# A change to a kernel

A Trainium2 kernel in Tile. Each change is traced through the code before it is run; then its result is given, and at the end why.

## The inputs

From the reference program:

~~~python
D_MODEL = 1024
BATCH = 1
SEQ = 256
DEPTH = 1
CHUNK = 64
GLA_HEADS = 4
GLA_DK = 64
GLA_DV = 128
GLA_GATE_RANK = 16
GLA_TAU = 16.0
ATT_HEADS = 8
ATT_DH = 64
IDX_HEADS = 8
IDX_DH = 32
TOPK_MAX = 256
Q_BLOCK = CHUNK
REL_BUCKETS = 32
REL_MAX_DIST = 128
N_GROUPS = 4
EXPERTS_PER_GROUP = 8
N_EXPERTS = N_GROUPS * EXPERTS_PER_GROUP
EXPERT_TOPK = 2
D_EXPERT = 128
EPS = 1e-6
GLA_QK_W = GLA_HEADS * GLA_DK
GLA_V_W = GLA_HEADS * GLA_DV
ATT_W = ATT_HEADS * ATT_DH
IDX_Q_W = IDX_HEADS * IDX_DH
SPLITS = (GLA_QK_W, GLA_QK_W, GLA_V_W, GLA_V_W, GLA_GATE_RANK, ATT_W, ATT_W, ATT_W, IDX_Q_W, IDX_DH, IDX_HEADS, D_MODEL, D_MODEL)
D_IN = 2 * GLA_QK_W + 2 * GLA_V_W + GLA_GATE_RANK + 3 * ATT_W + IDX_Q_W + IDX_DH + IDX_HEADS + 2 * D_MODEL
HEAD_DIM = 64
N_HEADS_FOX = 8
N_HEADS_DIL = 8
D_FOX = N_HEADS_FOX * HEAD_DIM
D_DIL = N_HEADS_DIL * HEAD_DIM
D_MIX = D_FOX + D_DIL
D_PROJ = 3 * D_FOX + 3 * D_DIL + N_HEADS_FOX
BLOCK = 128
ROPE_THETA = 10000.0
NEG = -1e30
def setup_inputs(seed=0):
    out = dict(first_inputs(seed))
    for name, value in second_inputs(seed + 1).items():
        if name != "x":
            out[name + "_2"] = value
    return out
def setup_inputs(seed=0):
    import zlib
    import numpy as np
    out = dict(_drawn_inputs(seed))
    spreads = {}
    factors = {'g_gla': 3.052,
     'g_q': 8.0,
     'g_k': 4.145,
     'b_re': 8.0,
     'q_norm_fox_2': 4.034,
     'q_norm_dil_2': 3.678,
     'k_norm_dil_2': 3.412,
     'out_norm_fox_2': 10.774,
     'out_norm_dil_2': 11.099,
     'b_router_group_2': 15.439,
     'b_router_expert_2': 27.009,
     'norm_ffn_2': 5.396}
    for name, (base, spread) in spreads.items():
        noise = np.random.default_rng([zlib.crc32(name.encode()), seed]).standard_normal(out[name].shape)
        drawn = base * np.exp(spread * noise) if base else spread * noise
        out[name] = jnp.asarray(drawn.astype(out[name].dtype))
    for name, factor in factors.items():
        out[name] = (out[name] * factor).astype(out[name].dtype)
    return out
~~~

## The kernel

This version passes the check below. Parts that the changes do not touch are left out, as marked.

~~~python
import math
from collections import deque
from contextlib import ExitStack
import ml_dtypes
import numpy as np
import concourse.bass as bass
import concourse.tile as tile
from concourse import mybir
from concourse._compat import with_exitstack
F32 = mybir.dt.float32
F32R = mybir.dt.float32r
BF16 = mybir.dt.bfloat16
# ... lines 13 to 17 left out
P = 128
T = 256
NT = 2
D = 1024
EPS = 1e-6
NEG = -1e30
CAP = 32
# ... lines 25 to 28 left out
WCOLS = 4096
# ... lines 30 to 36 left out
        self.at, self.parts, self.n = {}, [], 0
# ... lines 38 to 42 left out
        self.at[name] = (self.n, a.shape[1])
# ... lines 44 to 49 left out
def t5_bucket(rel):
    half, exact = 16, 8
# ... lines 52 to 61 left out
    def feat(name, shape=(8, P)):
# ... lines 63 to 82 left out
    same = (i[:, None] // 64) == (i[None, :] // 64)
# ... lines 84 to 122 left out
def two_blocks(ctx: ExitStack, tc: tile.TileContext, A: dict, at: dict, out: bass.AP):
    nc = tc.nc
    const = ctx.enter_context(tc.tile_pool(name="const", bufs=1))
    more = ExitStack()
    stream_a = ctx.enter_context(tc.tile_pool(name="stream_a", bufs=1))
    psum = ctx.enter_context(tc.tile_pool(name="psum", bufs=1, space=PSUM))
    slots = deque([(stream_a, N_STREAM)] * N_STREAM)
# ... lines 130 to 132 left out
        for _ in range(n):
            slots.insert(where, (pool, n))
    def keep_stream(where):
        pool = ctx.enter_context(tc.tile_pool(name="stream_k", bufs=1))
# ... lines 137 to 152 left out
    def open_phase(name, level="outer"):
        close_phase(level)
        pools[level] = stacks[level].enter_context(tc.tile_pool(name=name, bufs=1, side="right"))
    def bank(name="ps", bufs=4):
        return psum.tile([P, 512], F32, name=name, tag=name, bufs=bufs)
    def acc():
        return bank("acc", 4)
    def wtile(shape, dt=F32, *, tag, bufs, level=None):
        pool = const if level == "const" else pools[level or "outer"]
        return pool.tile(shape, dt, name=tag, tag=tag, bufs=bufs)
    def t4(shape, dt=F32):
        return wtile(shape, dt, tag="b4", bufs=b4[0], level="mid")
    def t5(shape, dt=F32):
        return wtile(shape, dt, tag="b5", bufs=2, level="misc")
    X = const.tile([P, NT, D], F32, name="X")
    packs = {}
    def load_pack(name, level="const"):
# ... lines 170 to 174 left out
    for tt in range(NT):
# ... lines 176 to 187 left out
    ident = con("ident")
# ... lines 189 to 195 left out
        ps = acc()
        for _ in range(n):
# ... lines 198 to 203 left out
    def wload(src, off, nk, n, step=8):
# ... lines 205 to 212 left out
    def split(v):
        n = 1
        for c in v.shape[1:]:
            n *= c
        r = []
        for tag in ("whi", "wlo"):
            t = wtile([P, 512], F32R, tag=tag, bufs=4)[:, :n]
            r.append(t if len(v.shape) == 2 else t.rearrange("p (k n) -> p k n", n=v.shape[2]))
# ... lines 221 to 223 left out
        with tc.high_priority(offset=SPLIT_AHEAD):
            turn[1] = nc.scalar.activation(r[0], v, AF.Copy)
# ... lines 226 to 235 left out
    def tok(tt):
        return slice(tt * P, (tt + 1) * P)
    def gemm_tok(ws, hT, accs, then=None):
        for k in range(8):
# ... lines 240 to 242 left out
            for w, ac in zip(ws, accs):
                wh, wl = split(w[:, k, :])
                products([(ac[tt][:, :w.shape[2]], [h[:, k, tok(tt)] for h in hT], (wh, wl), False, k == 0, k == 7, {})
                          for tt in range(NT)])
    def gemm_feat(w, hT, accs):
        for k in range(8):
            wh, wl = split(w[:, k, :])
            sl = [slice(b * P, (b + 1) * P) for b in range(4)]
            products([(accs[b // 2][:, (b % 2) * T:(b % 2 + 1) * T], (wh[:, sl[b]], wl[:, sl[b]]),
                       [h[:, k, :] for h in hT], True, k == 0 and b % 2 == 0, k == 7, {"skip_group_check": True})
                      for b in range(4)])
    def project(src, c0, ns, hT, then=None, step=8):
        ws = [wload(src, 8 * (c0 + sum(ns[:i])), 8, n, step) for i, n in enumerate(ns)]
        ac = [[acc() for _ in range(NT)] for _ in ns]
        gemm_tok(ws, hT, ac, then)
# ... lines 258 to 264 stand in the diff
        nc.vector.tensor_mul(t, y, y)
        nc.vector.tensor_mul(t, t, v)
        nc.vector.tensor_scalar(t, t, -0.5, 1.5, op0=OP.mult, op1=OP.add)
        nc.vector.tensor_mul(y, y, t)
        return y
    def token_rstd(r):
        ss = wtile([P, 2, NT], tag="ss", bufs=2)
        for c in range(2):
            for tt in range(NT):
                junk = wtile([P, 512], tag="sq", bufs=2, level="const")
                nc.scalar.activation(junk, X[:, tt, c * 512:(c + 1) * 512], AF.Square, accum_out=ss[:, c, tt:tt + 1])
        nc.vector.tensor_add(ss[:, 0], ss[:, 0], ss[:, 1])
        r.append(rsqrt_mean(ss[:, 0], NT, 1.0 / D))
    def to_feat(g):
        hi = wtile([P, 8, T], F32R, tag="aT_hi", bufs=1, level="inner")
        lo = wtile([P, 8, T], F32R, tag="aT_lo", bufs=1, level="inner")
        for kp in range(0, 8, 2):
            ps = bank()
            for tt in range(NT):
                for kk in range(2):
                    nc.tensor.transpose(ps[:, kk * T + tt * P:kk * T + (tt + 1) * P],
                                        X[:, tt, (kp + kk) * P:(kp + kk + 1) * P], ident)
            for kk in range(2):
                k = kp + kk
                s = ps[:, kk * T:(kk + 1) * T]
                nc.scalar.activation(hi[:, k, :], s, AF.Copy, scale=g[:, k:k + 1])
# ... lines 291 to 293 left out
    def scaled(dst, src, s):
        nc.scalar.activation(dst, src, AF.Copy, scale=s)
    def head_norm(ps2, rstd):
        q = t4([P, NT, 512])
        ss = wtile([P, NT, 8], tag="hss", bufs=2)
        for tt in range(NT):
            sq = wtile([P, 512], tag="sq", bufs=2, level="const")
            nc.scalar.activation(sq, ps2[tt], AF.Square, scale=rstd[:, tt:tt + 1])
            nc.vector.reduce_sum(ss[:, tt, :], sq.rearrange("p (h d) -> p h d", h=8), axis=AX.X)
        rs = rsqrt_mean(ss.rearrange("p t h -> p (t h)"), 16, 1.0 / 64)
        for tt in range(NT):
# ... lines 305 to 325 left out
        ps = bank()
# ... lines 327 to 342 left out
    def scores(tt, qT, kT, add_psum, add_sbuf, expo):
# ... lines 344 to 347 left out
        for prs in groups:
# ... lines 349 to 360 left out
            for r in range(2):
                if add_sbuf is not None:
                    add_sbuf(prob[:, r], pv[r], prs, r, tt, Kn)
                    nc.vector.reduce_max(mx[:, :, r], prob[:, r], axis=AX.X)
                else:
                    nc.vector.reduce_max(mx[:, :, r], pv[r], axis=AX.X)
            bias = expo(mx.rearrange("p n r -> p (n r)"), tt, 2 * prs[0], 2 * n)
            for s, pair in enumerate(prs):
                for r in range(2):
# ... lines 370 to 373 left out
                    done.append((h, prob, r, s))
        return tt, done, sm
    def values(scored, v):
        tt, done, sm = scored
# ... lines 378 to 380 left out
        o = bank()
        for b in range(0, len(todo), 4):
            ps = bank()
            for q, ((h, prob, r, s), kt) in enumerate(todo[b:b + 4]):
                nc.tensor.transpose(ps[:, q * P:(q + 1) * P], prob[:, r, s, tok(kt)], ident)
            pT = wtile([P, 512], tag="pT", bufs=2, level="const")
            if b % 8:
                nc.scalar.activation(pT, ps, AF.Copy)
            else:
                nc.vector.tensor_copy(pT, ps)
            for q, ((h, prob, r, s), kt) in enumerate(todo[b:b + 4]):
                nc.tensor.matmul(o[:, h * 64:(h + 1) * 64], pT[:, q * P:(q + 1) * P],
                                 v[:, kt, h * 64:(h + 1) * 64], start=kt == 0, stop=kt == tt)
        on = wtile([P, 512], tag="on", bufs=2, level="const")
        nc.vector.tensor_mul(on.rearrange("p (h d) -> p h d", h=8), o.rearrange("p (h d) -> p h d", h=8),
                             rc[:, :, None].to_broadcast([P, 8, 64]))
        return on
# ... lines 398 to 401 left out
    class Route:
        def __init__(self, g, wr, fast):
            self.fast = fast
            self.w = wtile([P, 8, 36], tag="wrg", bufs=1)
            nc.sync.dma_start(self.w.rearrange("p k n -> p (k n)"), A[wr])
            self.g = con(g)
            self.ss = wtile([P, 2, NT], tag="rss", bufs=1, level="const")
# ... lines 409 to 416 stand in the diff
                tc.keep_in_program_order(
                    nc.gpsimd.tensor_mul(self.w, self.w, self.g[:, :, None].to_broadcast([P, 8, 36])))
            xs = X[:, tt, c * 512:(c + 1) * 512]
            ps = bank()
            for k in range(4):
                nc.tensor.transpose(ps[:, k * P:(k + 1) * P], xs[:, k * P:(k + 1) * P], ident)
            h = wtile([P, 512], tag="pT", bufs=2, level="const")
            nc.vector.tensor_copy(h, ps)
            junk = wtile([P, 512], tag="sq", bufs=2, level="const")
            nc.scalar.activation(junk, xs, AF.Square, accum_out=self.ss[:, c, tt:tt + 1])
            for k in range(4):
# ... lines 428 to 437 stand in the diff
    r_ = []
    w = wload(w_in, 8 * IDX, 8, IDX_W, 2)
    load_pack("m1", "misc")
    ek = t4([P, A["ek"].shape[1]])
    packs["ek"] = ek
    nc.sync.dma_start(ek, A["ek"])
    load_pack("ck")
    before_b = const.tile([P, P], BF16, name="before_b")
    causal_b = const.tile([P, P], BF16, name="causal_b")
    relT = wtile([P, 512], tag="sq", bufs=2, level="const")
    dram = ctx.enter_context(tc.tile_pool(name="scratch", bufs=1, space=bass.MemoryType.DRAM))
    rel_d = dram.tile([8, 512], F32, name="rel_d")
    relB = wtile([P, 8, T], tag="relB", bufs=1, level="misc")
    a2 = [acc(), acc()]
# ... lines 452 to 454 left out
    ki = wtile([P, NT, 4, 32], tag="ki", bufs=1, level="misc")
    wi = wtile([P, NT, 8], tag="wi", bufs=1, level="misc")
    for tt in range(NT):
# ... lines 458 to 462 left out
    for tt in range(NT):
        ps = bank()
        for j in range(2):
            nc.tensor.transpose(ps[:, j * P:(j + 1) * P], qi[:, tt, j * P:(j + 1) * P], ident)
        nc.tensor.transpose(ps[:, 2 * P:3 * P], ki[:, tt].rearrange("p a d -> p (a d)"), ident)
        nc.scalar.activation(idxT[:, :, tok(tt)], ps[:, :3 * P].rearrange("p (j t) -> p j t", j=3), AF.Copy)
    masks = []
    for tt in range(NT):
        Kn = P * (tt + 1)
        sc = wtile([P, T], tag="score", bufs=2, level="misc")
        bk = [bank() for _ in range(4)]
        for j in range(2):
            for r in range(4):
                nc.tensor.matmul(bk[r][:, j * T:j * T + Kn], idxT[32 * r:32 * r + 32, j, tok(tt)],
# ... lines 477 to 488 left out
        for _ in range(8):
# ... lines 490 to 492 left out
        mk = wtile([P, T], BF16, tag="selmask", bufs=2, level="misc")
# ... lines 494 to 496 left out
    ps = bank()
# ... lines 498 to 509 left out
        ps = bank()
# ... lines 511 to 513 left out
    nc.gpsimd.tensor_copy(before_b, con("before"))
# ... lines 515 to 522 left out
    for tt in range(NT):
        scaled(vb[:, tt, :], a2[tt], rstd[:, tt:tt + 1])
    attT = [t4([P, 4, T], F32R) for _ in range(2)]
    for tt in range(NT):
        on = values(scores(tt, qTd, kTd, add_sel, add_rel, neg_max), vb)
# ... lines 528 to 532 left out
    for tt in range(NT):
# ... lines 534 to 537 left out
    ps = bank()
    for tt in range(NT):
# ... lines 540 to 543 left out
    for tt in range(NT):
        nc.tensor.matmul(zp[:, tt * T:(tt + 1) * T], alrT[:17, tok(tt)], con("wa2")[:17, :], start=True, stop=True)
    la = wtile([P, NT, 256], tag="la", bufs=1, level="misc")
    e = wtile([P, 512], tag="sq", bufs=2, level="const")
# ... lines 548 to 555 left out
    for tt in range(NT):
        nc.tensor.matmul(dp[:, tt * T:(tt + 1) * T], con("after"), la[:, tt, :], start=True, stop=True)
    ed = wtile([P, 512], tag="sq", bufs=2, level="const")
# ... lines 559 to 562 left out
    for tt in range(NT):
# ... lines 564 to 568 left out
        for tt in range(NT):
# ... lines 570 to 574 left out
    ps = bank()
    for pair in range(2):
        for tt in range(NT):
# ... lines 578 to 582 left out
    for tt in range(NT):
        scaled(vg[:, tt, :], a2[tt], rstd[:, tt:tt + 1])
    U = [bank() for _ in range(2)]
    for tt in range(NT):
# ... lines 587 to 604 left out
    for tt in range(NT):
# ... lines 606 to 613 left out
    for r in range(2):
        sq = wtile([P, 512], tag="sq", bufs=2, level="const")
# ... lines 616 to 622 left out
    for tt in range(NT):
        og = wtile([P, 512], tag="on", bufs=2, level="const")
# ... lines 625 to 635 left out
    for tt in range(NT):
        nc.gpsimd.tensor_mul(diag[:, tok(tt)], ident, rstd[:, tt:tt + 1].to_broadcast([P, P]))
    ps = bank()
# ... lines 639 to 661 left out
    route = Route("g_ffn", "wr1", True)
    wo.append(wload(A["w_out"], WCOLS, 8, 512))
    def xh(tt, c):
        return X[:, tt, c * 512:(c + 1) * 512]
    def mixed(b):
        ps = bank()
        s = slice(b * P, (b + 1) * P)
        for i, (w, src) in enumerate(((wg, glaT), (wa, attT))):
# ... lines 670 to 672 left out
        mm = wtile([P, 2, T], tag="on", bufs=2, level="const")
# ... lines 674 to 677 left out
        nc.scalar.activation(mh[:, b], m, AF.Copy)
        nc.vector.tensor_sub(ml[:, b], m, mh[:, b].bitcast(F32))
    def out_step(c, b, xo):
        wh, wl = split(wo[c][:, b, :])
        products([(xo[tt], (mh[:, b, tok(tt)], ml[:, b, tok(tt)]), (wh, wl), False, b == 0, b == 7, {})
                  for tt in range(NT)])
    xo = [[acc() for _ in range(NT)] for _ in range(2)]
# ... lines 685 to 687 left out
    route.room()
# ... lines 689 to 691 left out
    for b in range(8):
        out_step(1, b, xo[1])
        if b == 1:
            for tt in range(NT):
                nc.vector.tensor_add(xh(tt, 0), xh(tt, 0), xo[0][tt])
        if b == 3:
            route.part(0, 0)
        if b == 5:
            route.part(1, 0)
    for tt in range(NT):
        nc.vector.tensor_add(xh(tt, 1), xh(tt, 1), xo[1][tt])
        route.part(tt, 1)
    def moe(route, gI, br, wgate, wup, wdown, wlast, F, final, total):
        lp, ss, gI = route.lp, route.ss, con(gI)
        nc.vector.tensor_add(ss[:, 0], ss[:, 0], ss[:, 1])
        rstd = rsqrt_mean(ss[:, 0], NT, 1.0 / D)
# ... lines 708 to 716 stand in the diff
        R = range(NT)
        L, v4, eq, em, mk = (small(n, NT, c) for n, c in (("L", 36), ("v4", 4), ("eq", 4), ("em", 32), ("mk", 32)))
        gm, m4 = (small(n, NT, 1) for n in ("gm", "m4"))
        m8, mr = (small(n, NT, 8) for n in ("m8", "mr"))
        nc.gpsimd.memset(mr, 3e38)
        for tt in R:
            nc.vector.scalar_tensor_tensor(L[:, tt], lp[:, tt * 36:(tt + 1) * 36], rstd[:, tt:tt + 1], con(br),
                                           op0=OP.mult, op1=OP.add)
        nc.vector.reduce_max(gm, L[:, :, :4], axis=AX.X)
        nc.vector.tensor_tensor(eq, L[:, :, :4], gm.to_broadcast([P, NT, 4]), op=OP.is_equal)
        nc.vector.tensor_mul(eq, eq, con("rev4")[:, None, :].to_broadcast([P, NT, 4]))
        nc.vector.reduce_max(m4, eq, axis=AX.X)
        nc.vector.tensor_tensor(v4, eq, m4.to_broadcast([P, NT, 4]), op=OP.is_lt)
        nc.vector.scalar_tensor_tensor(em.rearrange("p t (g e) -> p t g e", g=4),
                                       v4[:, :, :, None].to_broadcast([P, NT, 4, 8]), NEG,
                                       L[:, :, 4:].rearrange("p t (g e) -> p t g e", g=4), op0=OP.mult, op1=OP.add)
        for tt in R:
            nc.vector.max(out=m8[:, tt], in_=em[:, tt])
        nc.vector.tensor_copy(mr[:, :, :2], m8[:, :, :2])
        for tt in R:
            nc.vector.match_replace(out=mk[:, tt], in_to_replace=mr[:, tt], in_values=em[:, tt], imm_value=-3e38)
        nc.vector.tensor_scalar(Ab, mk, -2e38, None, op0=OP.is_lt)
        pp = bank()
# ... lines 740 to 742 left out
        nc.tensor.matmul(pp[:, 32:64], ones_b, Ab[:, 0, :], start=False, stop=True)
        nc.tensor.matmul(pp[:, 64:96], ones_b, Ab[:, 0, :], start=True, stop=False)
        nc.tensor.matmul(pp[:, 64:96], ones_b, Ab[:, 1, :], start=False, stop=True)
        nc.vector.scalar_tensor_tensor(pos, Ab, -4096.0, pp[:, :64].rearrange("p (t e) -> p t e", t=2),
                                       op0=OP.mult, op1=OP.add)
# ... lines 748 to 754 stand in the diff
            return S
        keep_warm(4)
        S0 = select(0)
        n1 = F * 8 // 1024
        n2 = F // 128
        per = 2 * n1 + n2
        pieces = LAST_COLUMNS if n2 == 1 else tuple((r, 1) for r in range(n2))
        def wload_columns(c):
            w, r = stream_tile(), []
            for h, n in pieces:
                v = w[:, h * 1024:(h + n) * 1024]
                nc.sync.dma_start(v, bass.AP(tensor=wlast.tensor, offset=wlast.offset + c * P * WCOLS + h * 1024,
                                             ap=[[WCOLS, P], [1, n * 1024]]))
                r.append(v.rearrange("p (e n) -> p e n", e=4))
            return r
        def chunk(what, g, c):
            if what == 2 and g == 7:
                return wload_columns(c)
            src = (wgate, wup, wdown)[what]
            w = stream_tile()
# ... lines 775 to 780 stand in the diff
            if g < 8:
                order.append((0, g, 0))
            if g:
                order += [(2, g - 1, c) for c in range(n2)]
# ... lines 785 to 787 left out
        def fetch(n):
            while len(ready) < min(n, len(order)):
                if not final and len(ready) == len(order) - N_STREAM - 1:
                    shut_stream()
                ready.append(chunk(*order[len(ready)]))
        def take(*what):
            i = order.index(what)
# ... lines 795 to 801 stand in the diff
            nc.scalar.activation(j4[:, tt], L[:, tt, :4], AF.Exp, bias=ng[:, tt], accum_out=gs[:, tt])
            nc.scalar.activation(j8[:, tt, :2], m8[:, tt, :2], AF.Exp, bias=nm[:, tt], accum_out=den[:, tt])
            nc.scalar.activation(ex[:, tt], em[:, tt], AF.Exp, bias=nm[:, tt])
        tc.keep_in_program_order(nc.scalar.preload_act_table(AF.Silu))
        nc.vector.tensor_mul(f, gs, den)
        nc.vector.reciprocal(f, f)
        for tt in R:
            nc.vector.scalar_tensor_tensor(cw[:, tt, :, 1:], Ab[:, tt].rearrange("p (g e) -> p g e", e=4), f[:, tt],
                                           ex[:, tt].rearrange("p (g e) -> p g e", e=4), op0=OP.mult, op1=OP.mult)
            nc.vector.tensor_copy(cw[:, tt, :, 0], rstd[:, tt:tt + 1].to_broadcast([P, 8]))
        most = small("most_f", 1)
        nc.vector.reduce_max(most, pp[:, 64:96], axis=AX.X)
        most_i = wtile([P, 1], I32, tag="most", bufs=1)
        nc.vector.tensor_copy(most_i, most)
        def overflow():
# ... lines 817 to 850 stand in the diff
                        if n2 > 1:
                            v = v[:, :, :, bass.ds(s, 1)]
# ... lines 853 to 896 stand in the diff
                for i, (h, tt) in enumerate(todo):
                    nc.tensor.matmul(ps[:, kk * n:(kk + 1) * n], h[:, tt, kp + kk, :],
                                     S[:, tt].rearrange("p e s -> p (e s)"), start=i == 0, stop=i == len(todo) - 1)
            k = kp % (8 // gn)
            nc.vector.tensor_mul(XT[kp * gn // 8][:, k:k + 2, :], ps[:, :2 * n].rearrange("p (k s) -> p k s", k=2),
# ... lines 902 to 914 stand in the diff
            nc.vector.tensor_mul(sc[:, 4:8], ps[:, T + 1:T + 5], con("owner"))
            nc.vector.reduce_sum(sc[:, 1:2], sc[:, 4:8], axis=AX.X)
            nc.vector.tensor_mul(sc[:, 1:2], sc[:, 1:2], sc[:, 0:1])
            return ST, sc
        def combine(g, ST, yp, col, n):
            yh, yl = (wtile([P, 512], F32R, tag=tag, bufs=2, level="const")[:, :n] for tag in ("sq", "on"))
# ... lines 921 to 931 stand in the diff
            hid = wtile([P, n2, P], tag="on", bufs=2, level="const")
            nc.vector.scalar_tensor_tensor(hid.rearrange("s c p -> s p c"),
                                           gu[1][:, :F].rearrange("s (p c) -> s p c", c=n2), sc[:, 1:2],
# ... lines 935 to 941 stand in the diff
            nc.scalar.activation(t[:, :n2].rearrange("p c s -> p (c s)"), ps[:, :F], AF.Copy)
            return t
        def down(g, hT_, ST):
# ... lines 945 to 951 stand in the diff
                    for hf in range(2):
                        for j in range(4):
# ... lines 954 to 975 stand in the diff
                overflow()
# ... lines 977 to 989 stand in the diff
                        k = c * kn + kk
                        if i == 0 and fresh and k % 2 == 0 and k < 6:
                            gather(XT, S, k + 2)
                        for j in range(4):
                            mm = nc.tensor.matmul(gu[i][32 * j:32 * j + 32, :F],
                                             XT[k * gn // 8][:, k % (8 // gn), (g % gn) * P + 32 * j:(g % gn) * P + 32 * j + 32],
                                             w[:, j, kk * F:(kk + 1) * F], start=k == 0, stop=k == 7)
                        if i == 0 and c == 0 and kk == kn // 2 - 1 and last:
                            hT_ = turned(last[0])
                    if i == 0 and c == 0 and last:
                        down(g - 1, hT_, last[1])
# ... lines 1001 to 1006 stand in the diff
        down(7, turned(last[0]), last[1])
        if not final:
            more.close()
    moe(route, "g_ffn_i", "br1", A["w_gate"], A["w_up"], A["w_down"], A["w_last"], 128, False, 9)
# ... lines 1011 to 1017 left out
    w_in2 = A["w_in_2"]
# ... lines 1019 to 1022 left out
    def rope_tables(g):
        C = wtile([P, NT, 64], tag="ropeC", bufs=2, level="inner")
        S = wtile([P, NT, 64], tag="ropeS", bufs=2, level="inner")
        cos, sin = (con(n).rearrange("p (t d) -> p t d", t=2) for n in ("cos", "sin"))
        for hf in range(2):
# ... lines 1028 to 1030 left out
            nc.gpsimd.tensor_mul(S[:, :, hf * 32:hf * 32 + 32], sin, go)
        nc.gpsimd.tensor_scalar_mul(S[:, :, :32], S[:, :, :32], -1.0)
        return C, S
    def rope(q, g):
        C, S = rope_tables(g)
        r = t4([P, NT, 512])
        for tt in range(NT):
# ... lines 1038 to 1040 left out
            for hf in range(2):
                nc.vector.tensor_mul(u[:, :, hf * 32:hf * 32 + 32], qv[:, :, 32 - hf * 32:64 - hf * 32],
                                     S[:, tt, None, hf * 32:hf * 32 + 32].to_broadcast([P, 8, 32]))
# ... lines 1044 to 1059 left out
    for tt in range(NT):
# ... lines 1061 to 1067 left out
        junk = wtile([P, 512], tag="sq", bufs=2, level="const")
        feat_split(on, dst, tt, g)
        nc.scalar.activation(junk, on, AF.Square, accum_out=ss[:, tt:tt + 1])
    for tt in range(NT):
        on = values(scores(tt, qTr, kTr, None, add_dil, neg_max), vd)
# ... lines 1073 to 1099 left out
    nc.sync.dma_start(sel_b.rearrange("p h k -> p (h k)"), A["selrow"])
    def add_fox(o, hs, tt, Kn):
        for s, h in enumerate(hs):
            nc.tensor.matmul(o[:, s, :], sel_b[:96, h, :], cb[:96, :Kn], start=s == 0, stop=False,
                             skip_group_check=True)
        nc.tensor.matmul(o[:, :, Kn - P:Kn], ident_b, causal_b[:, None, :].to_broadcast([P, len(hs), P]),
                         start=False, stop=False, skip_group_check=True)
# ... lines 1107 to 1117 left out
    for tt in range(NT):
        scaled(va[:, tt, :], a2[tt], rstd[:, tt:tt + 1])
    wo2 = [wload(A["w_out_2"], (1 - i) * WCOLS, 4, D) for i in range(2)]
    close_phase("inner")
    route = Route("n_ffn", "wr2", False)
    open_stream(2, 3)
    foxT = [wtile([P, 4, T], F32R, tag="foxT", bufs=2) for _ in range(2)]
    fss = wtile([P, NT], tag="dss", bufs=2)
    def out_part(w, src, tts):
        xo = {(tt, c): acc() for tt in tts for c in range(2)}
        for c in range(2):
            for k in range(4):
                wh, wl = split(w[:, k, c * 512:(c + 1) * 512])
                products([(xo[tt, c], [x[:, k, tok(tt)] for x in src], (wh, wl), False, k == 0, k == 3, {})
                          for tt in tts])
        return xo
    def add_out(xo, rs):
        for (tt, c), a in xo.items():
            nc.vector.scalar_tensor_tensor(xh(tt, c), a, rs[:, tt:tt + 1], xh(tt, c), op0=OP.mult, op1=OP.add)
    on = values(scored[1], va)
    out_branch(on, foxT, fss, 1, con("gof"))
    add_out(out_part(wo2[0], dilT, (0, 1)), rsd)
# ... lines 1140 to 1146 stand in the diff
        xo = out_part(wo2[1], foxT, (tt,))
# ... lines 1148 to 1154 stand in the diff
    at = {n: (k, *v) for k, p in packs.items() for n, v in p.at.items()}
    arrays = {"x": a["x"], **{k: p.array() for k, p in packs.items()}}
    i = np.arange(P)
    sel = ((i[:, None] % 32) == np.arange(8)[None, :]) & (i[:, None] < 96)
    arrays["selrow"] = np.repeat(sel, P, 1).astype(ml_dtypes.bfloat16)
    arrays["wr1"] = router(a["w_rg"], a["w_re"].reshape(D, 32))
    arrays["wr2"] = router(a["w_router_group_2"], a["w_router_expert_2"].reshape(4, D, 8).transpose(1, 0, 2).reshape(D, 32))
    for n, k in (("w_in", 8), ("w_br_gla", 4), ("w_br_att", 4), ("w_out", 8), ("w_in_2", 8)):
        arrays[n] = by_column(a[n][0], k, LOADS[n])
# ... lines 1164 to 1171 stand in the diff
    w = a["w_down_2"][0, 28:].reshape(4, P, 4, 4, 256)
    arrays["w_last_2"] = np.ascontiguousarray(w.transpose(3, 1, 2, 0, 4)).reshape(4, P, WCOLS)
    return arrays, at
def kernel(**inputs):
    import concourse.bacc as _bacc
# ... lines 1177 to 1179 left out
    arrays, at = prepare(inputs)
    nc = _bacc.Bacc("TRN2", target_bir_lowering=False, num_devices=1)
    A = {n: nc.dram_tensor(n, v.shape, _mybir.dt.from_np(v.dtype), kind="ExternalInput").ap()
         for n, v in arrays.items()}
    out = nc.dram_tensor("out", (1, T, D), F32, kind="ExternalOutput").ap()
    with _tile.TileContext(nc) as tc:
        two_blocks(tc, A, at, out)
    r = _run(nc, [arrays], core_ids=[0])
    return r.results[0]["out"]
~~~

## The check

Each version is built for the chip and then run in the instruction-level simulator with its race detector on. The run must end, and the outputs must be finite and agree with the reference within bounds. A version can fail by a data race, a semaphore race, a deadlock, NaN or inf, wrong values, a read of memory that it has not written, or a refusal by the build. The simulator fills memory that was never written with NaN and refuses most reads of bytes that still belong to an earlier tile. Tile gives a tile its slot at its first write; tiles of one tag take their slots in the order in which the code first writes them, while other ready work may be reordered; a deadlock over slots is found when the kernel is built.

## Change 1, to the kernel above

~~~diff
--- before.py
+++ after.py
@@ -258,7 +258,7 @@
         return ac if len(ns) > 1 else ac[0]
     def rsqrt_mean(ss, n, scale):
         v, y, t = (wtile([P, 16], tag=tag, bufs=b, level="const")[:, :n]
-                   for tag, b in (("rs_v", 4), ("rs_y", 10), ("rs_t", 4)))
+                   for tag, b in (("rs_v", 2), ("rs_y", 10), ("rs_t", 2)))
         nc.vector.tensor_scalar(v, ss, scale, EPS, op0=OP.mult, op1=OP.add)
         nc.scalar.activation(y, v, AF.Ln)
         nc.scalar.activation(y, y, AF.Exp, scale=-0.5)
@@ -409,8 +409,7 @@
             self.lp, self.first = None, True
         def room(self):
             pool = more.enter_context(tc.tile_pool(name="routed", bufs=1))
-            names = ("H_hi", "H_lo") if self.fast else ("H",)
-            self.H = [pool.tile([P, NT, 8, P], F32R if self.fast else F32, name=n, tag=n, bufs=1) for n in names]
+            self.H = [pool.tile([P, NT, 8, P], F32R, name=n, tag=n, bufs=1) for n in ("H_hi", "H_lo")]
         def part(self, tt, c):
             if self.lp is None:
                 self.lp = bank()
@@ -428,10 +427,10 @@
                 nc.tensor.matmul(self.lp[:, tt * 36:(tt + 1) * 36], h[:, k * P:(k + 1) * P], self.w[:, 4 * c + k, :],
                                  start=self.first, stop=c == 1 and k == 3, skip_group_check=True)
                 self.first = False
-            xv = xs.rearrange("p (q k) -> p k q", k=8)
-            hs = [t[:, tt, :, c * 64:(c + 1) * 64] for t in self.H]
-            nc.scalar.activation(hs[0], xv, AF.Copy)
             if self.fast:
+                xv = xs.rearrange("p (q k) -> p k q", k=8)
+                hs = [t[:, tt, :, c * 64:(c + 1) * 64] for t in self.H]
+                nc.scalar.activation(hs[0], xv, AF.Copy)
                 nc.gpsimd.tensor_sub(hs[1], xv, hs[0].bitcast(F32))
     w_in = A["w_in"]
     hT = to_feat(con("g_mix"))
@@ -708,9 +707,10 @@
         open_phase("moe")
         if len(slots) < total:
             open_stream(total - len(slots), len(slots))
-        H = route.H
-        def small(name, *shape):
-            return wtile([P, *shape], tag=name, bufs=1)
+        H = route.H if route.fast else [X.rearrange("p t (k c) -> p t k c", k=8)]
+        one = 2 if route.fast else 1
+        def small(name, *shape, of=None):
+            return wtile([P, *shape], tag=of or name, bufs=1)
         cw = wtile([P, NT, 8, 5], tag="cw", bufs=1)
         pos = wtile([P, NT, 32], tag="pos", bufs=1)
         Ab = wtile([P, NT, 32], BF16, tag="Ab", bufs=1)
@@ -748,7 +748,7 @@
         gn = 2 if route.fast else 1
         def select(q):
             n = 4 * gn
-            S = wtile([P, NT, n, CAP], F32R if route.fast else F32, tag="S", bufs=2)
+            S = wtile([P, NT, n, CAP], F32R if route.fast else F32, tag="S", bufs=one)
             for tt in R:
                 nc.vector.tensor_tensor(S[:, tt], pos[:, tt, n * q:n * q + n, None].to_broadcast([P, n, CAP]),
                                         con("iota")[:, None, :].to_broadcast([P, n, CAP]), op=OP.is_equal)
@@ -775,6 +775,8 @@
             nc.sync.dma_start(w, bass.AP(tensor=src.tensor,
                                          offset=src.offset + (g * src.shape[1] + c) * P * WCOLS,
                                          ap=[[WCOLS, P], [1, WCOLS]]))
+            if what == 2 and n2 > 1:
+                return [w[:, c_ * 1024:(c_ + 1) * 1024].rearrange("p (e n) -> p e n", e=4) for c_ in range(n2)]
             return w.rearrange("p (e n) -> p e n", e=4)
         order = []
         for g in range(9):
@@ -795,7 +797,7 @@
             fetch(i + 1)
             return ready[i]
         ng, nm, gs, den, f = (small(n, NT, 1) for n in ("ng", "nm", "gs", "den", "f"))
-        j4, j8, ex = (small(n, NT, c) for n, c in (("j4", 4), ("j8", 8), ("ex", 32)))
+        j4, j8, ex = (small(n, NT, c, of=o) for n, c, o in (("j4", 4, "v4"), ("j8", 8, "mr"), ("ex", 32, "mk")))
         nc.vector.tensor_scalar_mul(ng, gm, -1.0)
         nc.vector.tensor_scalar_mul(nm, m8[:, :, 0:1], -1.0)
         for tt in R:
@@ -817,34 +819,35 @@
             count = nc.values_load(most_i[0:1, 0:1], min_val=0, max_val=T,
                                    skip_runtime_bounds_check_because="at most one slot for each token")
             with tc.If(count > CAP):
-                over = wtile([P, NT, 32], tag="over", bufs=1)
+                over = small("over", NT, 32, of="em")
                 nc.vector.tensor_scalar(over, pos, float(CAP - 4096) - 0.5, None, op0=OP.is_gt)
                 for tt in R:
                     ov = over[:, tt].rearrange("p (g e) -> p g e", e=4)
                     nc.vector.tensor_mul(ov, ov, cw[:, tt, :, 1:])
                     nc.vector.tensor_scalar_mul(over[:, tt], over[:, tt], rstd[:, tt:tt + 1])
-                XD = [wtile([P, 4, T], tag="XT", bufs=2) for _ in range(2)]
-                for kp in range(0, 8, 2):
-                    ps = bank()
-                    h = H[0][:, :, kp:kp + 2, :]
-                    if len(H) > 1:
-                        h = wtile([P, 512], tag="sq", bufs=2, level="const").rearrange("p (t k c) -> p t k c", t=2, k=2)
-                        nc.vector.tensor_add(h, H[0][:, :, kp:kp + 2, :].bitcast(F32), H[1][:, :, kp:kp + 2, :].bitcast(F32))
-                    for kk in range(2):
-                        for tt in R:
-                            nc.tensor.transpose(ps[:, kk * T + tt * P:kk * T + (tt + 1) * P], h[:, tt, kk], ident)
-                    for kk in range(2):
-                        k = kp + kk
-                        nc.vector.tensor_scalar_mul(XD[k // 4][:, k % 4, :], ps[:, kk * T:(kk + 1) * T], gI[:, k:k + 1])
                 W = [wtile([P, 512], tag=tag, bufs=2, level="const") for tag in ("sq", "sq", "pT", "pT")]
                 hs = wtile([P, 512], tag="on", bufs=2, level="const")[:, :P]
-                hT_ = wtile([P, T], tag="ST", bufs=3)
+                hT_ = wtile([P, T], tag="ST", bufs=1 + one)
                 ce = wtile([P, NT], tag="ce", bufs=1)
                 kn = 1024 // F
                 m = min(kn, 4)
                 def part(w, flat, off, ap):
                     nc.gpsimd.dma_start(w, bass.AP(tensor=flat.tensor, offset=flat.offset + off, ap=ap))
-                def hidden_part(g, j, s):
+                def turned_in(tts, XD):
+                    for kp in range(0, 8, 2):
+                        ps = misc()
+                        h = H[0][:, :, kp:kp + 2, :]
+                        if len(H) > 1:
+                            h = wtile([P, 512], tag="sq", bufs=2, level="const").rearrange("p (t k c) -> p t k c", t=2, k=2)
+                            nc.vector.tensor_add(h, H[0][:, :, kp:kp + 2, :].bitcast(F32),
+                                                 H[1][:, :, kp:kp + 2, :].bitcast(F32))
+                        n = len(tts) * P
+                        for kk in range(2):
+                            for i, tt in enumerate(tts):
+                                nc.tensor.transpose(ps[:, kk * n + i * P:kk * n + (i + 1) * P], h[:, tt, kk], ident)
+                        for kk in range(2):
+                            nc.vector.tensor_scalar_mul(XD(kp + kk), ps[:, kk * n:(kk + 1) * n], gI[:, kp + kk:kp + kk + 1])
+                def hidden_part(g, j, s, tts, XD):
                     for i, src in enumerate((wgate, wup)):
                         v = src[bass.ds(g, 1)].rearrange("g c p (e k s f) -> (g c p) e k s f", e=4, k=kn, f=P)
                         v = v[:, bass.ds(j, 1)]
@@ -853,44 +856,56 @@
                         for k in range(0, 8, m):
                             part(W[2 * i + k // 4][:, k % 4 * P:(k % 4 + m) * P].rearrange("p (k f) -> p k f", k=m),
                                  v, (k // kn) * P * WCOLS + k % kn * F, [[WCOLS, P], [F, m], [1, P]])
-                    for tt in R:
-                        pg = bank()
+                    for i, tt in enumerate(tts):
+                        pg = misc()
                         for q in range(2):
                             for k in range(8):
-                                nc.tensor.matmul(pg[:, q * P:(q + 1) * P], XD[k // 4][:, k % 4, tok(tt)],
+                                nc.tensor.matmul(pg[:, q * P:(q + 1) * P], XD(k)[:, i * P:(i + 1) * P],
                                                  W[2 * q + k // 4][:, k % 4 * P:(k % 4 + 1) * P],
                                                  start=k == 0, stop=k == 7)
                         nc.scalar.activation(hs, pg[:, :P], AF.Silu, scale=rstd[:, tt:tt + 1])
                         nc.vector.scalar_tensor_tensor(hs, hs, ce[:, tt:tt + 1], pg[:, P:2 * P],
                                                        op0=OP.mult, op1=OP.mult)
-                        pt = bank()
+                        pt = held[2] if final else bank()
                         nc.tensor.transpose(pt[:, :P], hs, ident)
                         nc.vector.tensor_copy(hT_[:, tok(tt)], pt[:, :P])
-                    v = wdown[bass.ds(g, 1)].rearrange("g c (s p) (e n) -> g c s p e n", s=n2, e=4)
-                    v = v[:, :, :, :, bass.ds(j, 1)]
                     if n2 > 1:
-                        v = v[:, :, bass.ds(s, 1)]
-                    for c in range(2):
-                        for r in range(n2):
-                            n = P // n2
-                            part(W[c][r * n:(r + 1) * n], v, r * (n // n2) * WCOLS + c * 512,
-                                 [[WCOLS, n // n2], [P * WCOLS, n2], [1, 512]] if n2 > 1
-                                 else [[WCOLS, P], [1, 512]])
-                    for tt in R:
+                        v = wdown[bass.ds(g, 1)].rearrange("g q (s p) (c e n) -> g q s p c e n", s=n2, c=n2, e=4)
+                        v = v[:, :, bass.ds(s, 1), :, :, bass.ds(j, 1)]
+                        for q in range(4):
+                            part(W[q // 2][:, q % 2 * 256:q % 2 * 256 + 256], v, q * P * WCOLS,
+                                 [[WCOLS, P // n2], [1024, n2], [1, 256]])
+                    else:
+                        v = wdown[bass.ds(g, 1)].rearrange("g c p (e n) -> (g c p) e n", e=4)[:, bass.ds(j, 1)]
                         for c in range(2):
-                            py = bank()
-                            nc.tensor.matmul(py, hT_[:, tok(tt)], W[c], start=True, stop=True)
-                            nc.vector.tensor_add(xh(tt, c), xh(tt, c), py)
-                with tc.For_i(0, 8, 1) as g:
-                    with tc.For_i(0, 4, 1) as j:
-                        nc.vector.tensor_copy(ce, over[:, :, bass.ds(g * 4 + j, 1)].rearrange("p t o -> p (t o)"))
-                        if n2 > 1:
-                            with tc.For_i(0, n2, 1) as s:
-                                hidden_part(g, j, s)
-                        else:
-                            hidden_part(g, j, 0)
+                            part(W[c], v, c * 512, [[WCOLS, P], [1, 512]])
+                    for tt in tts:
+                        for c in range(2):
+                            if final:
+                                nc.tensor.matmul(total_[tt][c], hT_[:, tok(tt)], W[c], start=False, stop=True,
+                                                 skip_group_check=True)
+                            else:
+                                py = bank()
+                                nc.tensor.matmul(py, hT_[:, tok(tt)], W[c], start=True, stop=True)
+                                nc.vector.tensor_add(xh(tt, c), xh(tt, c), py)
+                for tts in ((0, 1),) if route.fast else ((0,), (1,)):
+                    if route.fast:
+                        xd = [wtile([P, 4, T], tag="XT", bufs=2) for _ in range(2)]
+                        XD = lambda k: xd[k // 4][:, k % 4]
+                    else:
+                        xd = wtile([P, 8, P], tag="XT", bufs=1)
+                        XD = lambda k: xd[:, k]
+                    turned_in(tts, XD)
+                    with tc.For_i(0, 8, 1) as g:
+                        with tc.For_i(0, 4, 1) as j:
+                            nc.vector.tensor_copy(ce, over[:, :, bass.ds(g * 4 + j, 1)].rearrange("p t o -> p (t o)"))
+                            if n2 > 1:
+                                with tc.For_i(0, n2, 1) as s:
+                                    hidden_part(g, j, s, tts, XD)
+                            else:
+                                hidden_part(g, j, 0, tts, XD)
         def gather(XT, S, kp):
-            ps = bank()
+            ps = misc(gn == 1)
             n = gn * P
             for kk in range(2):
                 todo = [(h, tt) for tt in R for h in H]
@@ -902,13 +917,13 @@
                                  gI[:, kp:kp + 2, None].to_broadcast([P, 2, n]))
         def scatter(g, S):
             es = slice(4 * (g % gn), 4 * (g % gn) + 4)
-            ps = bank()
+            ps = misc()
             for tt in R:
                 nc.tensor.transpose(ps[:, tok(tt)], S[:, tt, es].rearrange("p e s -> p (e s)").bitcast(F32), ident)
             for tt in R:
                 nc.tensor.matmul(ps[:, T:T + 5], S[:, tt, es].rearrange("p e s -> p (e s)").bitcast(F32),
                                  cw[:, tt, g], start=tt == 0, stop=tt == NT - 1)
-            ST = wtile([P, T], F32R, tag="ST", bufs=3)
+            ST = wtile([P, T], F32R, tag="ST", bufs=1 + one)
             nc.scalar.activation(ST, ps[:, :T], AF.Copy)
             sc = wtile([P, 8], tag="sc", bufs=3)
             nc.vector.tensor_copy(sc[:, 0:1], ps[:, T:T + 1])
@@ -921,11 +936,16 @@
             nc.scalar.activation(yh, yp[:, :n], AF.Copy)
             nc.vector.tensor_sub(yl, yp[:, :n], yh.bitcast(F32))
             for tt in R:
-                ps = bank()
+                if final:
+                    ps = total_[tt][col // 512][:, col % 512:col % 512 + n]
+                else:
+                    ps = bank()[:, :n]
                 for i, y in enumerate((yh, yl)):
-                    nc.tensor.matmul(ps[:, :n], ST[:, tok(tt)], y, start=i == 0, stop=i == 1)
+                    nc.tensor.matmul(ps, ST[:, tok(tt)], y, start=i == 0 and (not final or (g == 0 and col % 512 == 0)),
+                                     stop=i == 1, skip_group_check=final)
                 xs = X[:, tt, col:col + n]
-                nc.vector.tensor_add(xs, xs, ps[:, :n])
+                if not final or g == 7:
+                    nc.vector.tensor_add(xs, xs, ps)
                 if final and g == 7:
                     (nc.scalar if col >= 768 else nc.gpsimd).dma_start(out[0, tok(tt), col:col + n], xs)
         def hidden(gu, sg, sc):
@@ -935,7 +955,7 @@
                                            sg[:, :F].rearrange("s (p c) -> s p c", c=n2), op0=OP.mult, op1=OP.mult)
             return hid
         def turned(hid):
-            ps = bank()
+            ps = misc()
             for c in range(n2):
                 nc.tensor.transpose(ps[:, c * P:(c + 1) * P], hid[:, c, :], ident)
             t = wtile([P, 4, P], tag="pT", bufs=2, level="const")
@@ -945,7 +965,15 @@
             def step(yp, j, c, w):
                 js = slice(32 * j, 32 * j + 32)
                 nc.tensor.matmul(yp[js], hT_[:, c, js], w, start=c == 0, stop=c == n2 - 1)
-            if g < 7:
+            if n2 > 1:
+                for q in range(4):
+                    w = take(2, g, q)
+                    yp = down_room()
+                    for c in range(n2):
+                        for j in range(4):
+                            step(yp[:, :256], j, c, w[c][:, j])
+                    combine(g, ST, yp, q * 256, 256)
+            elif g < 7:
                 yp = [acc() for _ in range(2)]
                 for c in range(n2):
                     w = take(2, g, c)
@@ -954,22 +982,29 @@
                             step(yp[hf], j, c, w[:, j, hf * 512:(hf + 1) * 512])
                 for hf in range(2):
                     combine(g, ST, yp[hf], hf * 512, 512)
-            elif n2 == 1:
+            else:
                 for (h, n), w in zip(pieces, take(2, g, 0)):
                     yp = acc()
                     for j in range(4):
                         step(yp[:, :256 * n], j, 0, w[:, j])
                     combine(g, ST, yp, h * 256, 256 * n)
-            else:
-                for q in range(4):
-                    w = take(2, g, q)
-                    yp = acc()
-                    for c in range(n2):
-                        for j in range(4):
-                            step(yp[:, :256], j, c, w[c][:, j])
-                    combine(g, ST, yp, q * 256, 256)
         kn = 1024 // F
         last = None
+        total_ = [[acc() for _ in range(2)] for _ in R] if final else None
+        held = [bank() for _ in range(4)] if final else None
+        turn_ = [0]
+        def misc(half=False):
+            if not final:
+                return bank()
+            if not half:
+                return held[3]
+            turn_[0] ^= 256
+            return held[3][:, turn_[0]:turn_[0] + 256]
+        def down_room():
+            if not final:
+                return acc()
+            turn_.append(256 - turn_.pop() if len(turn_) > 1 else 0)
+            return held[2][:, turn_[1]:turn_[1] + 256]
         S_next = S0
         for g in range(8):
             if g == 4:
@@ -977,13 +1012,13 @@
             fresh = g % gn == 0
             if fresh:
                 S = S_next
-                XT = [wtile([P, 8 // gn, gn * P], tag="XT", bufs=2) for _ in range(gn)]
+                XT = [wtile([P, 8 // gn, gn * P], tag="XT", bufs=one) for _ in range(gn)]
                 gather(XT, S, 0)
-            if g % gn == gn - 1 and g < 7:
+            if route.fast and g % gn == gn - 1 and g < 7:
                 S_next = select((g + 1) // gn)
             gu = []
             for i in range(2):
-                gu.append(acc())
+                gu.append(held[i] if final else acc())
                 for c in range(n1):
                     w = take(i, g, c)
                     for kk in range(kn):
@@ -1001,6 +1036,8 @@
                 if i == 0:
                     with tc.issue_after(mm.ins):
                         ST, sc = scatter(g, S)
+                    if not route.fast and g < 7:
+                        S_next = select(g + 1)
                     sg = wtile([P, 512], tag="sq", bufs=2, level="const")
                     nc.scalar.activation(sg[:, :F], gu[0][:, :F], AF.Silu, scale=sc[:, 0:1])
             last = (hidden(gu, sg, sc), ST)
@@ -1140,7 +1177,6 @@
     on = values(scored[0], va)
     out_branch(on, foxT, fss, 0, con("gof"))
     close_phase("mid")
-    route.room()
     open_stream(1, len(slots))
     for tt in (1, 0):
         rsf = rsqrt_mean(fss[:, tt:tt + 1], 1, 1.0 / 512)
@@ -1148,7 +1184,7 @@
         for c in range(2):
             nc.vector.scalar_tensor_tensor(xh(tt, c), xo[tt, c], rsf, xh(tt, c), op0=OP.mult, op1=OP.add)
             route.part(tt, c)
-    moe(route, "n_ffn_i", "br2", A["w_gate_2"], A["w_up_2"], A["w_down_2"], A["w_last_2"], 512, True, 10)
+    moe(route, "n_ffn", "br2", A["w_gate_2"], A["w_up_2"], A["w_down_2"], A["w_last_2"], 512, True, 10)
 def prepare(inputs):
     a = {k: np.ascontiguousarray(v) for k, v in inputs.items()}
     packs = tables(a)
@@ -1164,8 +1200,14 @@
     arrays["w_out_2"] = np.concatenate([by_column(h, 4, (D,)) for h in a["w_out_2"].reshape(2, 512, D)], 1)
     for x in ("", "_2"):
         for n in ("w_gate", "w_up", "w_down"):
-            w = a[n + x].reshape(8, 4, P, -1, 1024)
-            arrays[n + x] = np.ascontiguousarray(w.transpose(0, 3, 2, 1, 4)).reshape(8, -1, P, WCOLS)
+            w = a[n + x]
+            if x and n == "w_down":
+                w = w.reshape(8, 4, P, 4, 4, 256).transpose(0, 4, 2, 3, 1, 5)
+            else:
+                if x:
+                    w = w.reshape(32, 8, P, -1).swapaxes(1, 2)
+                w = w.reshape(8, 4, P, -1, 1024).transpose(0, 3, 2, 1, 4)
+            arrays[n + x] = np.ascontiguousarray(w).reshape(8, -1, P, WCOLS)
     w = a["w_down"][0, 28:].reshape(4, P, D)
     arrays["w_last"] = np.concatenate([w[:, :, h * 256:(h + n) * 256].transpose(1, 0, 2).reshape(P, -1)
                                        for h, n in LAST_COLUMNS], 1)[None]
~~~

### Trace

1. Hunks in order.
 - `rsqrt_mean`: tags `rs_v`, `rs_t` go from 4 slots to 2.
 - `Route.room`/`part`: H copies only for the fast route.
 - `moe` head: `H` becomes a view of `X` in the final call; `one` is 1 there; `small` takes `of`.
 - `select`: tag `S` has `one` slots. `chunk`: down weights come back as a list.
 - `j4`, `j8`, `ex`, `over` share tags `v4`, `mr`, `mk`, `em`.
 - `overflow`: `turned_in`, passes per token tile, new down-weight DMA, sums into `total_`.
 - `gather`, `scatter`, `turned`, `combine`, `down`: PSUM from `held` and `total_` when final.
 - Loop: `XT` has `one` slots and `select(g + 1)` moves. The last calls drop `room`, use `"n_ffn"`, and `prepare` re-lays the weights.

2. `rs_v`, `rs_t` at 2 slots. Each call's last read of `v` and `t` lies inside that call, so a third call waits only on work earlier in the code. No cycle.

3. Aliased small tiles. `v4` is last read by the `em` instruction and `j4` is written later. `mr` is last read by `match_replace`, before `j8`. `mk` is last read by the `Ab` compare, before `ex`. `em` is last read by the `ex` activation, and `over` is written at g=4. Shapes fit: `[NT,4]`, `[NT,8]`, `[NT,32]`.

4. Does raw `X` match what H held? The old H had `"p (q k) -> p k q"`, k=8, so entry (k, m) was feature 8m+k. The view `"p t (k c)"` gives feature 128k+c. Weights: `w.reshape(32, 8, P, -1).swapaxes(1, 2)` puts feature 128k+p in row p, slot k, and the later reshape keeps k outer over 512 columns. The gain must be [p,k] for 128k+p. `self.g[:, :, None]` multiplies router weights against transposes of `xs[:, k*P:(k+1)*P]`, so `n_ffn` has that order. The pool that holds `n_ffn` is in left-out lines; `con(gI)` is called where it was before, and nothing printed shows it closed.

5. Is X changed while it is still the gather source? `if not final or g == 7:` guards the add; `down(7, ...)` runs after gather 7. The overflow block adds into `total_`, not X. X stays whole until the end.

6. Down weights. `reshape(8,4,P,4,4,256).transpose(0,4,2,3,1,5)` is (g,q,p,c,e,n), 4·4·256 = 4096 per row. `chunk` cuts `w[:, c_*1024:...]` as `e n` with n=256, so `w[c][:, j]` is [128,256]. The hidden index is 4p+c on both sides, from `"s (p c) -> s p c"`. `w_last_2` is (q,p,c,e,n), the same. `take(2, g, q)` runs q=0..3, as `order` lists c.

7. PSUM slots when final. `acc` has 4 slots, all taken by `total_`; `ps` has 4, all taken by `held`. A later `bank()` or `acc()` would wait for ever. Callers checked: `gather`, `scatter`, `turned`, `turned_in` and `pg` use `misc`, giving `held[3]`; `pt` is `held[2]`; `gu` is `held[i]`; `down` uses `down_room`; `combine` uses `total_`; the `bank()` and `acc()` that remain lie on non-final branches. `keep_warm(4)` and `pp` come before. `pp` is last read by the `most` reduction, before `held[3]` is needed, and `lp` by L. The scan finds no extra claimant.

8. Accumulation in `total_`. At g=0, col=0, i=0, start is true: the Trainium skill's PSUM page says this clears the bits of the whole 2 KiB bank on the written quadrants, here all four. i=1 adds. At col=256 start is false, the bits there are clear, so the write overwrites, then adds. col=512 starts bank c=1. At g=3 every matmul adds. At g=7 each 256-column slice is complete before its `tensor_add`. The overflow matmul at g=4 has start false over 512 columns; down(0) to down(2) have set all of them.

9. Shared halves. `turn_` starts [0]; `misc(True)` gives 256, 0, 256...; `down_room` appends 0, then 256 − popped: 0, 256, 0. A start in one half clears the other half's bits. Is a group open there? In `gather` each kk group is two adjacent matmuls; in `down` the earlier q has reached c=3 before the next q starts. Cleared bits leave the data readable. Could ACT read one half while PE writes the other? Both are the one tile `held[2]`, and Tile serializes same-bank accesses of two engines within a tensor, with queue order between two TensorE instructions. That closes the collision as well.

10. Single slots. `S`: gathers k=2,4,6 run at k=0,2,4 of i=0, then `scatter(g, S)`, then `select(g + 1)`; every reader precedes the new write. `XT`: its last reader is i=1, k=7, ahead of the next gather. `ST` has 2 slots: ST(g−1) is last read by `down(g - 1)`, called at i=0,c=0, before `scatter(g)`. At g=4, ST(3) lives and `hT_` takes the other slot, freed before ST(4).

11. Overflow contents. `W` is allocated before `h`, but a slot comes at first write and `h` is written first in the fast route; the final route makes no `h`. `xd` [P,8,128] for the second pass needs the first pass's loops finished, which precede it. The DMA source `[[4096,32],[1024,4],[1,256]]` yields 128 rows 4p'+c for slice s, matching contiguous f = 128s+row of the hidden part; destination `W[q // 2]`, column `q % 2 * 256`, is output column 256q. `XD(k)[:, i*P:(i+1)*P]` uses the local index i, while `ce` and `rstd` use tt. The fast route's `[[WCOLS, P], [1, 512]]` is the former form.

12. Names and space. `misc`, `held`, `total_`, `down_room` are bound before the loop that first calls their users. `route.H` is read only if `fast`, and `part` touches it only there. Dropping the final route's F32 H saves 2·8·128·4 = 8 KiB per partition; other tags shrink or stay.

13. Weighing: no printed line gives a fault. The riskiest new access is the long-lived accumulation in `total_` with one start per bank, closed by `(g == 0 and col % 512 == 0)` and col rising from 0. What is left open is the pool of `n_ffn` and the build of the dynamic overflow slices. The forecast is a pass.

Verdict before the run: it passes the check (chance of passing: 77 in 100).

### Result

The version passed the check.

## Why change 1 passed

A near version deadlocked:

~~~text
DeadlockException: Deadlock detected!
Tile on_3163 (needed by I-3162, BassTileConditionalBlock from kernel.py::821) is waiting for a slot of tag 'on' (without tag= or offset=, a tile's tag is its name) of pool 'const' (bufs=2); only 1 of that tag's slots is held (by on_3153), but this control-flow block can't start until as many are free as its body uses.
Tile w_3730 (needed by I-3731, InstDMACopy from kernel.py::775) is waiting for a slot of tag 'w' (without tag= or offset=, a tile's tag is its name) of pool 'stream_k' (bufs=1); all of that tag's slots are held by w_3314.
[cut]
~~~

From that version to this one:

~~~diff
--- before.py
+++ after.py
@@ -820,5 +820,5 @@
                                    skip_runtime_bounds_check_because="at most one slot for each token")
             with tc.If(count > CAP):
-                over = wtile([P, 512], tag="on", bufs=2, level="const")[:, :64].rearrange("p (t e) -> p t e", t=NT)
+                over = small("over", NT, 32, of="em")
                 nc.vector.tensor_scalar(over, pos, float(CAP - 4096) - 0.5, None, op0=OP.is_gt)
                 for tt in R:
~~~

It holds because the block under `with tc.If(count > CAP):` needs only one slot of tag `on`, and one is free.

`overflow()` runs at g = 4, before `turned(last[0])`. The `hid` made at the end of g = 3, from `tag="on", bufs=2`, still awaits that read. It therefore holds one of the two slots across the block, and cannot be released until code after the block has run.

In the near version the body used two: `over` from `tag="on"`, and `hs` from the same tag. The message gives the rule: the block "can't start until as many are free as its body uses". It adds that one slot is held, by `on_3153`. That holder is likely the g = 3 `hid`; the message prints no such name. Two were needed and one was free, so the build found a cycle. The wait for `w_3730` on `w_3314` appears in the same message; its link to the block is cut off.

Here `over = small("over", NT, 32, of="em")` takes the `em` slot. The last read of `em` before it is the `ex` activation, ahead of the block. `hs` alone then needs `on`.

On a chip. No chip run of this version is shown, and a pass in the simulator leaves that open.

The trace in hindsight. The forecast was right, but the place that could most easily break was not examined. Step 3 found that `over` may take `em` after the `ex` activation, which is half of the reason. Step 10 made the matching slot count for `ST` ("ST(3) lives and `hT_` takes the other slot"). No step made it for `on`, where `hid` and `hs` fill both slots. Step 4 rested on left-out lines for the pool of `n_ffn`. The pass settles that doubt, and the one about building the dynamic overflow slices. Whether the inputs took the overflow branch is not shown.

To carry over. When a tile inside a Tile conditional block changes tag, count all slots of that tag the body uses, and add the tiles that the body does not use, written before the block, that cannot be released until code after the block has run; the sum must fit `bufs`.
